# A change to a kernel

A Trainium2 kernel in raw Bass. Each change is traced through the code before it is run; then its result is given, and at the end why.

## The inputs

From the reference program:

~~~python
D_MODEL = 1024
BATCH = 1
SEQ = 1024
DEPTH = 1
DEC_BATCH = 8
DEC_SEQ = 8
PAST_LEN = 2048
PAGE_SIZE = 128
D_MIX = D_MODEL
N_HEADS_ATT = 8
HEAD_DIM_ATT = (D_MIX // 2) // N_HEADS_ATT
ATT_W = N_HEADS_ATT * HEAD_DIM_ATT
N_IDX_HEADS = 4
IDX_DIM = 64
TOP_K_MAX = 256
Q_BLOCK = 128
N_HEADS_GDN = 4
HEAD_DIM_K = 128
HEAD_DIM_V = (D_MIX - ATT_W) // N_HEADS_GDN
GDN_K = N_HEADS_GDN * HEAD_DIM_K
GDN_V = N_HEADS_GDN * HEAD_DIM_V
CONV_W = 4
CONV_CH = 2 * GDN_K + GDN_V
CHUNK = 64
D_FF = 4 * D_MODEL
EPS = 1e-6
SPLIT_SIZES = (ATT_W, ATT_W, ATT_W, N_IDX_HEADS * IDX_DIM, IDX_DIM, N_IDX_HEADS,
               CONV_CH, N_HEADS_GDN, N_HEADS_GDN, GDN_V)
N_IN = 3 * ATT_W + N_IDX_HEADS * IDX_DIM + IDX_DIM + N_IDX_HEADS + CONV_CH + 2 * N_HEADS_GDN + GDN_V
kernel_name = 'hybrid_dsa_gated_deltanet_step'
_drawn_inputs = setup_inputs
def setup_inputs(seed: int = 0) -> dict:
    key = jax.random.key(seed)
    ks = jax.random.split(key, 24)
    f32 = jnp.float32
    nrm = lambda k, shape, s: jax.random.normal(k, shape, f32) * s
    n_pages = PAST_LEN // PAGE_SIZE
    n_used = DEC_BATCH * n_pages
    n_phys = n_used + n_used // 4
    perm = jax.random.permutation(ks[0], n_phys).astype(jnp.int32)
    page_table = perm[:n_used].reshape(DEC_BATCH, n_pages)
    dt = jnp.exp(jax.random.uniform(ks[1], (DEPTH, N_HEADS_GDN), f32, math.log(1e-3), math.log(1e-1)))
    dt_bias = dt + jnp.log(-jnp.expm1(-dt))
    a_log = jnp.log(jax.random.uniform(ks[2], (DEPTH, N_HEADS_GDN), f32, 1.0, 16.0))
    return {
        'x_prompt': nrm(ks[3], (BATCH, SEQ, D_MODEL), 1.0),
        'x_sample': nrm(ks[4], (DEC_BATCH, DEC_SEQ, D_MODEL), 1.0),
        'cache_k': nrm(ks[5], (DEPTH, n_phys, PAGE_SIZE, N_HEADS_ATT, HEAD_DIM_ATT), 1.0),
        'cache_v': nrm(ks[6], (DEPTH, n_phys, PAGE_SIZE, N_HEADS_ATT, HEAD_DIM_ATT), 1.0),
        'cache_kidx': nrm(ks[7], (DEPTH, n_phys, PAGE_SIZE, IDX_DIM), 1.0),
        'state_ssm': nrm(ks[8], (DEPTH, DEC_BATCH, N_HEADS_GDN, HEAD_DIM_K, HEAD_DIM_V), HEAD_DIM_K ** -0.5),
        'state_conv': nrm(ks[9], (DEPTH, DEC_BATCH, CONV_W - 1, CONV_CH), 1.0),
        'page_table': page_table,
        'norm_mix': 1.0 + nrm(ks[10], (DEPTH, D_MODEL), 0.02),
        'w_in': nrm(ks[11], (DEPTH, D_MODEL, N_IN), D_MODEL ** -0.5),
        'conv_w': nrm(ks[12], (DEPTH, CONV_W, CONV_CH), CONV_W ** -0.5),
        'a_log': a_log,
        'dt_bias': dt_bias,
        'norm_gdn_out': 1.0 + nrm(ks[13], (DEPTH, HEAD_DIM_V), 0.02),
        'w_out': nrm(ks[14], (DEPTH, D_MIX, D_MODEL), D_MIX ** -0.5),
        'norm_mlp': 1.0 + nrm(ks[15], (DEPTH, D_MODEL), 0.02),
        'w_up': nrm(ks[16], (DEPTH, D_MODEL, D_FF), D_MODEL ** -0.5),
        'w_down': nrm(ks[17], (DEPTH, D_FF, D_MODEL), D_FF ** -0.5),
        'norm_final': 1.0 + nrm(ks[18], (D_MODEL,), 0.02),
    }
def setup_inputs(seed=0):
    import zlib
    import numpy as np
    out = dict(_drawn_inputs(seed))
    spreads = {}
    factors = {'norm_gdn_out': 6.383, 'norm_mlp': 3.308, 'norm_final': 2.903}
    for name, (base, spread) in spreads.items():
        noise = np.random.default_rng([zlib.crc32(name.encode()), seed]).standard_normal(out[name].shape)
        drawn = base * np.exp(spread * noise) if base else spread * noise
        out[name] = __import__('jax').numpy.asarray(drawn.astype(out[name].dtype))
    for name, factor in factors.items():
        out[name] = (out[name] * factor).astype(out[name].dtype)
    return out
~~~

## The kernel

This version passes the check below. Parts that the changes do not touch are left out, as marked.

~~~python
from contextlib import ExitStack
import numpy as np
import concourse.bass as bass
from concourse import mybir
F32 = mybir.dt.float32
F32R = mybir.dt.float32r
BF16 = mybir.dt.bfloat16
I32 = mybir.dt.int32
ALU = mybir.AluOpType
ACT = mybir.ActivationFunctionType
AX_X = mybir.AxisListType.X
P = 128
# ... lines 13 to 26 left out
G, DK = 4, 128
GW = G * DK
CW = 4
# ... lines 30 to 114 left out
class Kernel:
    def __init__(self, nc, ctx, a):
        self.nc, self.ctx, self.a = nc, ctx, a
        self.in_use = []
        self.stored = {n: nc.alloc_semaphore(name=n + "_stored") for n in STORES}
# ... lines 120 to 142 left out
        self.g_mix = self.view(m.take(KD), KD)
        self.g_mlp = self.view(m.take(KD), KD)
        self.conv_w = self.view(m.take(CF * CW), CF, CW)
        self.gdn_row = self.view(m.take(GW), G, DK)
        self.a_row = self.view(m.take(2 * G), 2 * G)
        self.table = self.view(m.take(DB * NPG), DB * NPG).bitcast(I32)
        self.eps = self.view(m.take(1), 1)
# ... lines 150 to 156 left out
        self.xc_at = m.take(CF * (SEQ + CW - 1))
# ... lines 158 to 193 left out
    def sem(self, name):
        self.in_use.append(self.nc.alloc_semaphore(name=name))
        return self.in_use[-1]
# ... lines 197 to 313 left out
def stage_mixer_projection(k):
# ... lines 315 to 323 left out
    m = Map(k.hT_at)
    k.scP = [None] * NT
    sc_at = {}
    for t in range(FIRST_SEL, NT):
        sc_at[t] = m.take((t + 1) * P)
        k.scP[t] = k.view(sc_at[t], (t + 1) * P)
    sc_at[NT] = m.take(LS)
    scS = k.view(sc_at[NT], LS)
    k.sc_words = lambda t, w: k.view(sc_at[t], w)
    tap_at = m.at
    rel = [k.view(m.take(512), 512) for _ in range(2)]
    qi_dup = k.view(m.take(NI * 2 * DI), NI, 2 * DI)
    NTAP = 6
    c_pieces = [(0, 384), (384, 384), (768, 256)]
    tap = [k.view(tap_at + j * 384, 384) for j in range(NTAP)]
    assert tap_at + NTAP * 384 <= LASTING
    xc = k.view(k.xc_at, CF, SEQ + CW - 1)
    m = Map(k.xc_at)
    qiT = k.view(m.take(2 * TOK), 2, TOK)
    kiT = k.view(m.take(SEQ), SEQ)
    pages = [k.view(m.take(NPG // 2 * DI), NPG // 2, DI) for _ in range(4)]
    kT = [k.view(m.take(NPG // 4 * PAGE), NPG // 4, PAGE) for _ in range(4)]
    qiB = k.view(m.take(DB * NI * DS), DB, NI * DS)
    kiN = k.view(m.take(NS), NS)
    wi_s = k.view(m.take(NI), NI)
    w_pick = [k.view(m.take(NI), NI) for _ in range(2)]
    w_row = k.view(m.take(2), 2)
    stage_at = k.low_at - 2 * TOK - 2 * SEQ
    assert m.at <= stage_at
    m = Map(k.xc_at + 2 * TOK + SEQ + 4 * (NPG // 2) * DI)
    bf_stage = k.view(m.take(NC_COLS - F_COLS), NC_COLS - F_COLS)
    assert m.at <= stage_at
    m = Map(k.hT_at)
    x_in = [k.view(m.take(D), D) for _ in range(3)]
    xn = [k.view(m.take(D), D) for _ in range(2)]
    sqr = k.view(m.take(D), D)
    tmp = [[k.view(m.take(512), 4, P) for _ in range(2)] for _ in range(2)]
    stat = k.view(m.take(3 * (NT + 1)), 3, NT + 1)
    assert m.at <= LASTING
    stage = [k.view(stage_at + i * TOK, TOK) for i in range(2)]
    stage_t = [k.view(stage_at + 2 * TOK + i * SEQ, NT, P) for i in range(2)]
    m = Map(k.low_at)
    raw = k.view(m.take(KD * P), KD, P)
    w_half = k.view(m.take(NT * NI), NT, NI)
    smp = [k.view(m.take(NS), NS) for _ in range(2)]
    order = (7, 4, 2, 6, 5, 3)
    top = Threshold(k, [(P, k.scP[t]) for t in order] + [(NS, scS)], m.at)
    assert top.end <= k.split
    PROMPT, SAMPLE = list(range(NT - FIRST_SEL)), [NT - FIRST_SEL]
    LANES = (PROMPT[0:3], PROMPT[3:6])
    names = ("w_hi", "w_lo", "made", "kept", "turned", "turn_kept", "dup", "halved",
             "p_made", "p_relued", "p_summed", "s_prep", "s_prep_pe", "s_turned", "s_kept", "s_made", "s_relued", "s_summed", "s_drained",
             "masked", "tapped", "added", "silued")
    (w_hi, w_lo, made, kept, turned, turn_kept, dup, halved,
     p_made, p_relued, p_summed, s_prep, s_prep_pe, s_turned, s_kept, s_made, s_relued, s_summed, s_drained,
     masked, tapped, added, silued) = (k.sem("fr_" + n) for n in names)
    raw_landed, landed = k.ix_landed[0], k.kidx_landed
    NX = NT + 1
    loaded = k.sems("norm_loaded", 3)
    x_names = ("squared", "rooted", "rstd", "normed", "turned", "kept", "rounded", "rest")
    squared, rooted, scaled, normed, x_turned, x_kept, rounded, rest = (k.sem("norm_" + n) for n in x_names)
    ident_landed, gain_landed, const_landed, eps_set = (k.sem("const_" + n) for n in ("ident_landed", "gain_landed", "landed", "eps"))
    n_const = 2 + 1 + CW + G + 2 + 1
    out_f, out_t = [k.stored["mix0"], k.stored["mix1"]], [k.stored["mix2"], k.stored["mix3"]]
    out_ix = k.stored["kidx"]
    seq = [(n, j) for j in range(3) for n in range(2)] + [(n, j) for n in range(2, NF) for j in range(3)]
    kept_at, made_at, count = {}, {}, 0
    for s, (n, j) in enumerate(seq):
        count += 1 + (tiles[n][0] == "c" and j != 1)
        kept_at[n, j], made_at[n, j] = count, s + 1
    turns = lambda s: [] if s < 6 else [(0, s - 6), (1, s - 6)] if s < 9 else [(seq[s][0] - 1, seq[s][1])]
    turn_no, count = {}, 0
    for n, (kind, *_) in enumerate(tiles):
        for j in range(3):
            if j == 2 or kind in TURNED or kind == "ki":
                turn_no[n, j] = count
                count += 1
    f_sent = lambda n: sum(1 for i in range(n % 2, n + 1, 2) if tiles[i][0] in ("q", "k"))
    t_sent = lambda n: sum(1 for i in range(n % 2, n + 1, 2) if tiles[i][0] in TURNED)
    items = [(t, c, min(512, (t + 1) * P - c), f)
             for f in range(2) for t in range(FIRST_SEL, NT) for c in range(0, (t + 1) * P, 512)]
    P_AT = 8
    prompt_items = lambda s: [i for i in (2 * (s - P_AT), 2 * (s - P_AT) + 1) if 0 <= i < len(items)]
    PREP_AT = P_AT + -(-len(items) // 2)
    S_AT = PREP_AT + 1
    S_STEP = 5
    OWN_AT = S_AT + 4 * S_STEP
    LAST, EARLY = 3 * NF - 1, 12
    FIRST_PIECES = {4: (0, 1), 7: (2, 3)}
    def due_p(s):
        if s < OWN_AT + 2:
            return max(0, (s + 1 - PREP_AT) * EARLY // (OWN_AT + 2 - PREP_AT))
        return EARLY + min(Threshold.PASSES - EARLY, (s - OWN_AT - 1) * (Threshold.PASSES - EARLY) // (LAST - OWN_AT - 2))
    def due_s(s):
        return max(0, min(Threshold.PASSES, (s - OWN_AT - 1) * Threshold.PASSES // (LAST - OWN_AT - 2)))
    NH = NI * DS
    def load_pages(q, x):
        half, g, bb = x // 8, x // 4 % 2, x % 4
        if x >= 4:
            q.wait_ge(s_turned, x - 3)
        for p in range(NPG // 2):
            at = (4 * g + bb) * NPG + half * (NPG // 2) + p
            page = q.value_load(k.table[0:1, at:at + 1], min_val=0, max_val=a["cache_kidx"].shape[1] - 1)
            q.dma_start(pages[x % 4][:, p, :], a["cache_kidx"][0, bass.ds(page, 1), :, :].rearrange("a p d -> p (a d)")).then_inc(landed[x % 4], 16)
    with nc.Block() as block:
        @block.sync
        def _(sp):
            w = a["w_in"][0].rearrange("(k p) n -> p k n", p=P)
            def load(n):
                kind, f, off, cols = tiles[n]
                sp.wait_ge(w_lo, n)
                sp.dma_start(raw, w[:, :, off:off + P]).then_inc(raw_landed, 16)
            ident_at, ident_w = CONST_AT["ident"]
# ... lines 437 to 442 stand in the diff
            sp.dma_start(bf_stage, a["const"][:, F_COLS:NC_COLS]).then_inc(const_landed, 16)
            sp.dma_start(k.table[0:1, :], a["page_table"].rearrange("b n -> (b n)").rearrange("(a n) -> a n", a=1)).then_inc(const_landed, 16)
            for t in range(3, NX):
                sp.wait_ge(normed, t - 2)
                sp.dma_start(x_in[t % 3][0:rows_of(t), :], k.load_x(t)).then_inc(loaded[t % 3], 16)
                if t == 3:
# ... lines 449 to 464 stand in the diff
                if n == 2:
                    sp.wait_ge(turn_kept, turn_no[0, 2] + 2)
                    sp.dma_start(a["new_kidx_prompt"][0, 0].rearrange("(t p) d -> p t d", p=P), k.kiwi[:, :, 0:DI]).then_inc(out_ix, 16)
                    sp.dma_start(a["new_kidx_sample"][0].rearrange("b t d -> (b t) d"), k.psI[0:NS, IX_KI:IX_KI + DI]).then_inc(out_ix, 16)
                if n == 3:
                    sp.wait_ge(const_landed, 16 * n_const)
                    for x in range(2):
                        load_pages(sp, x)
                for s in range(3 * n, 3 * n + 3):
                    y, u = divmod(s - S_AT, S_STEP)
                    if 0 <= y < 3 and u == 0:
                        for bb in range(2):
                            load_pages(sp, 4 * (y + 1) + bb)
            sp.wait_ge(out_ix, 32)
        @block.gpsimd
        def _(pool):
            def send_staged(n):
                kind, f, _, _ = tiles[n]
                pool.wait_ge(kept, kept_at[n, 2])
                pool.dma_start(a[kind + "_T"][f * P:(f + 1) * P, :], stage[n % 2][:, 0:SEQ]).then_inc(out_f[n % 2], 16)
            def send_turned(n):
                kind, f, _, _ = tiles[n]
                pool.wait_ge(turn_kept, turn_no[n, 1] + 2)
                rows = a["z"] if kind == "z" else a[f"new_{kind}_prompt"][0, 0].rearrange("t h d -> t (h d)")
                pool.dma_start(rows.rearrange("(t p) n -> p t n", p=P)[:, :, f * P:(f + 1) * P], stage_t[n % 2]).then_inc(out_t[n % 2], 16)
            def add_taps(f, c):
                i = 3 * f + c
                w = c_pieces[c][1]
                for j in range(1, CW):
                    pool.wait_ge(tapped, CW * i + j + 1)
                    if j > 1:
                        pool.wait_ge(added, (CW - 1) * i + j - 1)
                    acc = tap[CW * i % NTAP][:, 0:w]
                    pool.tensor_tensor(acc, acc, tap[(CW * i + j) % NTAP][:, 0:w], ALU.add).then_inc(added, 1)
            def low(n):
# ... lines 500 to 507 stand in the diff
                    part, cols = slice(4 * half, 4 * half + 4), slice(t * P, t * P + r)
                    pool.wait_ge(rounded, 2 * t + half + 1)
                    pool.tensor_tensor(k.f_lo[:, part, cols], tmp[t % 2][half][:, :, 0:r], k.f_hi[:, part, cols], ALU.subtract).then_inc(rest, 1)
                if t == 0:
                    low(0)
                if t == 3:
                    low(1)
            for n in range(NF + 1):
                if n and n + 1 < NF:
                    low(n + 1)
                if n == 0:
                    pool.wait_ge(kept, kept_at[0, 2])
                    for lo in (0, DI):
                        pool.dma_start(kiT[lo:lo + DI, :], stage[0][0:DI, 0:SEQ]).then_inc(dup, 16)
                if n == 3:
                    pool.wait_ge(const_landed, 16 * n_const)
                    for x in range(2, 4):
                        load_pages(pool, x)
                if n and tiles[n - 1][0] in TURNED:
                    send_turned(n - 1)
                if n < NF and tiles[n][0] in ("q", "k"):
                    send_staged(n)
                if n > FIRST_C:
                    for j in range(3):
                        add_taps(n - 1 - FIRST_C, j)
                for s in range(3 * n, 3 * n + 3):
                    y, u = divmod(s - S_AT, S_STEP)
                    if 0 <= y < 3 and u == 1:
                        for bb in range(2, 4):
                            load_pages(pool, 4 * (y + 1) + bb)
            for i in range(2):
                last = FIRST_C - 1 - (FIRST_C - 1 - i) % 2
                pool.wait_ge(out_f[i], 16 * f_sent(last))
                pool.wait_ge(out_t[i], 16 * t_sent(last))
        @block.tensor
        def _(pe):
            def product(n, j):
                kind, f, off, cols = tiles[n]
                at, w = pieces[j]
                s = made_at[n, j] - 1
                if j == 0:
                    pe.wait_ge(w_lo, n + 1)
                if n == 0:
                    pe.wait_ge(rest, 2 * (-(-(at + w) // P)))
                if s >= NB:
                    pe.wait_ge(kept, kept_at[seq[s - NB]])
                for c in range(KD):
                    last = split_product(pe, k.psum[s % NB][0:cols, 0:w], (k.fw_hi[:, n % 2, c, 0:cols], k.fw_lo[:, n % 2, c, 0:cols]),
                                         (k.f_hi[:, c, at:at + w], k.f_lo[:, c, at:at + w]), c == 0, c == KD - 1)
                last.then_inc(made, 1)
            def turn(n, j):
                if (n, j) not in turn_no:
                    return
                kind, f, off, cols = tiles[n]
                if turn_no[n, j]:
                    pe.wait_ge(turn_kept, turn_no[n, j] + 1 if n else turn_no[n, j])
                pe.wait_ge(kept, kept_at[n, 2])
                bank = k.psum[NB]
                if j < 2:
                    for i in range(4):
                        t = 4 * j + i
                        last = pe.transpose(bank[:, i * cols:(i + 1) * cols], stage[n % 2][0:cols, t * P:(t + 1) * P], k.c["ident"][0:cols, 0:cols])
                else:
                    src = (smp[n % 2] if kind == "c" else qiT[:, f, SEQ:TOK] if kind == "qi" else stage[n % 2][0:cols, SEQ:TOK])
                    last = pe.transpose(bank[0:NS, 0:cols], src, k.c["ident"][0:cols, 0:cols])
                last.then_inc(turned, 1)
            def prompt_scores(i):
                t, c, w, f = items[i]
                if i == 0:
                    pe.wait_ge(dup, 32)
                if (t, c) == (FIRST_SEL, 0):
                    pe.wait_ge(kept, kept_at[1 + f, 2])
                if i >= 2:
                    pe.wait_ge(p_summed, 2 * (i - 1))
                for par in range(2):
                    rows = slice(par * DI, (par + 1) * DI)
                    pe.matmul(k.psum[4 + 2 * (i % 2) + par][:, 0:w], qiT[rows, f, t * P:(t + 1) * P], kiT[rows, c:c + w],
                              start=True, stop=True).then_inc(p_made, 1)
# ... lines 586 to 595 left out
            def sample_turn(y, bb):
                x = 4 * y + bb
                pe.wait_ge(landed[bb], 16 * (NPG // 2) * (y + 1))
# ... lines 599 to 636 left out
            for t in range(NX):
                r = rows_of(t)
                pe.wait_ge(normed, t + 1)
                if t == 0:
                    pe.wait_ge(ident_landed, 16)
# ... lines 642 to 674 left out
        def _(act):
# ... lines 676 to 681 left out
            def keep(n, j):
# ... lines 683 to 687 left out
                if kind == "c":
                    if j == 0:
                        if f == 0:
                            act.wait_ge(masked, len(PROMPT) + 1)
                        if f == (stage_at - k.xc_at) // (SEQ + CW - 1):
                            for i in range(2):
                                last = FIRST_C - 1 - (FIRST_C - 1 - i) % 2
                                act.wait_ge(out_f[i], 16 * f_sent(last))
                                act.wait_ge(out_t[i], 16 * t_sent(last))
                        act.activation(xc[:, f, 0:CW - 1], k.eps.to_broadcast([P, CW - 1]), ACT.Copy, scale=0.0).then_inc(kept, 1)
                    if j < 2:
                        act.copy(xc[:, f, CW - 1 + at:CW - 1 + at + w], bank[:, 0:w]).then_inc(kept, 1)
                    else:
                        act.copy(xc[:, f, CW - 1 + at:CW - 1 + SEQ], bank[:, 0:SEQ - at]).then_inc(kept, 1)
                        act.copy(smp[n % 2], bank[:, SEQ - at:w]).then_inc(kept, 1)
                elif kind == "qi":
                    act.copy(qiT[:, f, at:at + w], bank[:, 0:w]).then_inc(kept, 1)
                else:
                    if j == 0 and n - 2 >= 0:
                        if tiles[n - 2][0] in ("q", "k"):
                            act.wait_ge(out_f[n % 2], 16 * f_sent(n - 2))
                        elif tiles[n - 2][0] == "ki":
                            act.wait_ge(dup, 32)
                    if n == 4 and j == 0:
                        act.wait_ge(dup, 32)
                    act.activation(stage[n % 2][0:cols, at:at + w], bank[0:cols, 0:w], ACT.Copy,
                                   scale=HD ** -0.5 if kind == "q" else 1.0).then_inc(kept, 1)
            def keep_turned(n, j):
                if (n, j) not in turn_no:
                    return
                kind, f, off, cols = tiles[n]
                act.wait_ge(turned, turn_no[n, j] + 1)
                bank = k.psum[NB]
                if kind == "ki" and j < 2:
                    act.copy(k.kiwi[:, 4 * j:4 * j + 4, :], bank[:, 0:4 * cols].rearrange("p (t c) -> p t c", t=4)).then_inc(turn_kept, 1)
                elif kind == "ki":
                    act.copy(k.psI[0:NS, IX_KI:IX_KI + DI], bank[0:NS, 0:DI]).then_inc(turn_kept, 1)
                    act.copy(k.psI[0:NS, IX_WI:IX_W], bank[0:NS, DI:cols]).then_inc(turn_kept, 1)
                elif j < 2:
                    if j == 0 and n - 2 >= 0 and tiles[n - 2][0] in TURNED:
                        act.wait_ge(out_t[n % 2], 16 * t_sent(n - 2))
                    act.copy(stage_t[n % 2][:, 4 * j:4 * j + 4, :].rearrange("p t c -> p (t c)"), bank[:, :]).then_inc(turn_kept, 1)
                else:
                    dst = {"qi": k.psI, "q": k.psA, "k": k.psA[:, AW:], "v": k.psA[:, 2 * AW:], "z": k.psZ, "c": k.psC}[kind]
                    act.copy(dst[0:NS, f * P:(f + 1) * P], bank[0:NS, 0:P]).then_inc(turn_kept, 1)
            def relu(i):
                t, c, w, f = items[i]
                for par in range(2):
                    bank = k.psum[4 + 2 * (i % 2) + par]
                    act.wait_ge(p_made, 2 * i + par + 1)
                    act.activation(bank[:, 0:w], bank[:, 0:w], ACT.Relu).then_inc(p_relued, 1)
            def keep_page(y, bb):
                x = 4 * y + bb
                act.wait_ge(s_turned, x + 1)
                if y:
                    act.wait_ge(s_made, 2 * y)
                act.copy(kT[bb].rearrange("p a n -> p (a n)"), k.psum[4 + bb % 2][:, :]).then_inc(s_kept, 1)
            def taps(f, c):
                i = 3 * f + c
                at, w = c_pieces[c]
                act.wait_ge(kept, kept_at[FIRST_C + f, 2])
                for j in range(CW):
                    before = CW * i + j - NTAP
                    if before >= 0 and before % CW:
                        act.wait_ge(added, (CW - 1) * (before // CW) + before % CW)
                    elif before >= 0:
                        act.wait_ge(silued, before // CW + 1)
                    act.activation(tap[(CW * i + j) % NTAP][:, 0:w], xc[:, f, at + j:at + j + w], ACT.Copy, scale=k.conv_w[:, f, j:j + 1]).then_inc(tapped, 1)
            def silu(f, c):
                i = 3 * f + c
                at, w = c_pieces[c]
                act.wait_ge(added, (CW - 1) * (i + 1))
                act.activation(xc[:, f, at:at + w], tap[CW * i % NTAP][:, 0:w], ACT.Silu).then_inc(silued, 1)
            def length(t):
                r = rows_of(t)
                act.wait_ge(loaded[t % 3], 16 * (t // 3 + 1))
                if t:
                    act.wait_ge(squared, t)
                act.activation(sqr[0:r, :], x_in[t % 3][0:r, :], ACT.Square, accum_out=stat[0:r, 0, t:t + 1]).then_inc(squared, 1)
                act.wait_ge(squared, t + 1)
                if t == 0:
                    act.wait_ge(eps_set, 1)
                act.activation(stat[0:r, 1, t:t + 1], stat[0:r, 0, t:t + 1], ACT.Sqrt, scale=1.0 / D, bias=k.eps[0:r, :]).then_inc(rooted, 1)
            def high_x(t):
                r = rows_of(t)
                for half in range(2):
                    act.wait_ge(x_kept, 2 * t + half + 1)
                    act.copy(k.f_hi[:, 4 * half:4 * half + 4, t * P:t * P + r], tmp[t % 2][half][:, :, 0:r]).then_inc(rounded, 1)
            length(0)
            for t in range(NX):
                if t + 1 < NX:
                    length(t + 1)
                high_x(t)
                if t == 0:
                    high(0)
                if t == 3:
                    high(1)
                if t == 7:
                    for s in FIRST_PIECES[4]:
                        keep(*seq[s])
            for s in range(2, 3 * NF):
                n, j = seq[s]
                keep(n, j)
                if s == 4:
                    high(2)
                if s >= 6 and j == 0 and n + 1 < NF:
                    high(n + 1)
                for tn, tj in turns(s):
                    keep_turned(tn, tj)
                for i in prompt_items(s):
                    relu(i)
                y, u = divmod(s - S_AT, S_STEP)
                if 0 <= y < 4 and u < 2:
                    keep_page(y, 2 * u)
                    keep_page(y, 2 * u + 1)
                if n > FIRST_C:
                    f = n - 1 - FIRST_C
                    if 3 * f + j:
                        silu((3 * f + j - 1) // 3, (3 * f + j - 1) % 3)
                    taps(f, j)
            keep_turned(NF - 1, 2)
            for i in range(3 * (CF - 1), 3 * CF):
# ... lines 810 to 813 left out
        def _(dve):
# ... lines 815 to 830 left out
                dve.wait_ge(turn_kept, turn_no[2, 2] + 2)
                for i in range(2):
                    last = dve.tensor_copy(qi_dup[0:NS, :, i * DI:(i + 1) * DI], k.psI[0:NS, 0:NI * DI].rearrange("p (h d) -> p h d", h=NI))
                last = dve.tensor_scalar(wi_s[0:NS, :], k.psI[0:NS, IX_WI:IX_WI + NI], DI ** -0.5 * NI ** -0.5, None, ALU.mult)
                last.then_inc(s_prep, 1)
            def sample_lay():
                dve.wait_ge(s_prep_pe, 1)
                dve.tensor_copy(qiB.rearrange("p b (h q) -> p b h q", h=NI),
                                k.psum[7][:, 0:NI * NS].rearrange("p (h b q) -> p b h q", h=NI, b=DB)).then_inc(s_prep, 1)
                dve.tensor_copy(kiN[0:DI, :], k.psum[7][0:DI, NI * NS:(NI + 1) * NS]).then_inc(s_prep, 1)
                for g in range(2):
                    at = (NI + 1) * NS + g * NI
                    dve.tensor_tensor(w_pick[g], k.psum[7][:, at:at + NI], k.c["head_ix"], ALU.mult).then_inc(s_prep, 1)
                dve.wait_ge(s_prep, 5)
                for g in range(2):
                    dve.reduce_sum(w_row[:, g:g + 1], w_pick[g], AX_X).then_inc(s_prep, 1)
            def sample_relu(y):
                g = y % 2
                dve.wait_ge(s_prep, 7)
                for par in range(2):
                    dve.wait_ge(s_made, 2 * y + par + 1)
                    if y:
                        dve.wait_ge(s_summed, 2 * (y - 1) + par + 1)
                    dve.tensor_scalar(rel[par], k.psum[4 + par][:, :], 0.0, w_row[:, g:g + 1], ALU.max, ALU.mult).then_inc(s_relued, 1)
            def sample_drain(half):
                dve.wait_ge(s_summed, 4 * (half + 1))
                for par in range(2):
                    dst = scS[0:NS, 0:PAST].rearrange("q (j r n) -> q r j n", r=2, n=PAGE)[:, par, 4 * half:4 * half + 4, :]
                    dve.tensor_copy(dst, k.psum[6 + par][0:NS, :].rearrange("q (j n) -> q j n", j=4)).then_inc(s_drained, 1)
            def own_relu():
                for g in range(2):
                    dve.wait_ge(s_made, 8 + g + 1)
                    dve.wait_ge(s_summed, 8)
                    dve.tensor_scalar(rel[g][:, 0:NS], k.psum[4 + g][:, 0:NS], 0.0, w_row[:, g:g + 1], ALU.max, ALU.mult).then_inc(s_relued, 1)
            def own_scores():
                dve.wait_ge(s_summed, 10)
                dve.tensor_tensor(scS[0:NS, PAST:LS], k.psum[6][0:NS, 0:NS], k.c["score_new"][0:NS, :], ALU.add).then_inc(masked, 1)
            def norm(t):
                r = rows_of(t)
                dve.wait_ge(rooted, t + 1)
                dve.reciprocal(stat[0:r, 2, t:t + 1], stat[0:r, 1, t:t + 1]).then_inc(scaled, 1)
                if t >= 2:
                    dve.wait_ge(x_turned, t - 1)
                dve.wait_ge(scaled, t + 1)
                dve.tensor_scalar(xn[t % 2][0:r, :], x_in[t % 3][0:r, :], stat[0:r, 2, t:t + 1], None, ALU.mult).then_inc(normed, 1)
            def keep_x(t):
                r = rows_of(t)
                dve.wait_ge(x_turned, t + 1)
                if t == 0:
                    dve.wait_ge(gain_landed, 16)
                if t >= 2:
                    dve.wait_ge(rest, 2 * (t - 1))
                for half in range(2):
                    src = k.psum[4 + 2 * (t % 2) + half][:, :].rearrange("p (f n) -> p f n", f=4)[:, :, 0:r]
                    g = k.g_mix[:, 4 * half:4 * half + 4].unsqueeze(2).to_broadcast([P, 4, r])
                    dve.tensor_tensor(tmp[t % 2][half][:, :, 0:r], src, g, ALU.mult).then_inc(x_kept, 1)
            dve.memset(k.eps, EPS).then_inc(eps_set, 1)
            norm(0)
            for t in range(NX):
# ... lines 890 to 896 stand in the diff
                dve.tensor_copy(k.b[name], bf_stage[:, at - F_COLS:at - F_COLS + w])
            done_p = done_s = 0
            for s in range(3 * NF):
                n, j = seq[s]
                if s == 8:
                    dve.wait_ge(turn_kept, turn_no[0, 1] + 1)
                    dve.tensor_scalar(w_half, k.kiwi[:, :, DI:DI + NI], DI ** -0.5 * NI ** -0.5, None, ALU.mult).then_inc(halved, 1)
                    dve.wait_ge(halved, 1)
                for i in prompt_items(s):
                    sum_heads(i)
                if s == PREP_AT - 1:
                    sample_prep()
                if s == PREP_AT:
                    sample_lay()
                y, u = divmod(s - S_AT, S_STEP)
                if 0 <= y < 4 and u == 2:
                    sample_relu(y)
                if 0 <= y < 4 and u == 3 and y % 2:
                    sample_drain(y // 2)
                if s == OWN_AT:
                    own_relu()
                if s == OWN_AT + 1:
                    own_scores()
                if s == PREP_AT:
                    dve.wait_ge(masked, len(PROMPT))
                if s == OWN_AT + 2:
                    dve.wait_ge(masked, len(PROMPT) + 1)
                while done_p < due_p(s):
                    for i, lane in enumerate(LANES):
                        top.tally_lane(dve, lane, done_p)
                        if i or done_p:
                            top.choose_lane(dve, LANES[1 - i], done_p - (1 - i))
                    done_p += 1
                    if done_p == Threshold.PASSES:
                        top.choose_lane(dve, LANES[1], done_p - 1)
                while done_s < due_s(s):
                    top.tally_lane(dve, SAMPLE, done_s)
                    top.choose_lane(dve, SAMPLE, done_s)
                    done_s += 1
            sem = k.sem("fr_finish")
            n = top.finish(dve, PROMPT, k.banks[:, 4 * 512:4 * 512 + SEQ], sem, 0)
            top.finish(dve, SAMPLE, k.banks[:, 4 * 512:4 * 512 + LS // 2], sem, n)
    k.begin_middle_part()
def stage_conv(k):
    nc, a = k.nc, k.a
    xc = k.view(k.xc_at, CF, SEQ + CW - 1)
    n_all = NT + 1
    m = Map(k.spare_at)
    k.qkvS = k.view(m.take(CF * NS), CF, NS)
    k.gates = k.view(m.take(4 * n_all * G), 4, n_all * G)
    k.small_at = m.at
    m = Map(k.free_at)
    k.lengths = L = Lengths(k)
    state = k.view(m.take(CC), CC)
    tail = k.view(m.take(CC), CC)
    xs = k.view(m.take(CF * DB * (DS + CW - 1)), CF * DB, DS + CW - 1)
    tap = [k.view(m.take(CF * NS), CF * DB, DS) for _ in range(2)]
    ab = k.view(m.take(n_all * 2 * G), n_all, 2 * G)
# ... lines 955 to 957 left out
    landed, out_sem = k.sem("cv_landed"), k.stored["conv"]
    turned, tails, laid = k.sem("cv_turned"), k.sem("cv_tails"), k.sem("cv_laid")
# ... lines 960 to 962 left out
    with nc.Block() as block:
# ... lines 964 to 968 left out
        def _(sp):
            sp.dma_start(k.view(k.z_at, NT, GW), a["z"].rearrange("(t p) n -> p t n", p=P)).then_inc(z_landed, 16)
            sp.dma_start(state[0:DB * (CW - 1), :], a["state_conv"][0].rearrange("b j c -> (b j) c")).then_inc(landed, 16)
            n = 0
            for b in range(DB):
                sp.dma_start(a["new_conv_sample"][0, b], k.psC[b * DS + DS - CW + 1:(b + 1) * DS, :]).then_inc(out_sem, 16)
# ... lines 975 to 977 left out
            sp.dma_start(a["new_conv_prompt"][0, 0], tail[0:CW - 1, :]).then_inc(out_sem, 16)
# ... lines 979 to 981 left out
        def _(pe):
            for f in range(CF):
                last = pe.transpose(k.psum[f // 4][0:CW - 1, (f % 4) * P:(f % 4 + 1) * P], xc[:, f, SEQ:SEQ + CW - 1], k.c["ident"])
            for f in range(CF):
                last = pe.transpose(k.psum[4 + f // 6][:, (f % 6) * NS:(f % 6 + 1) * NS], k.psC[0:NS, f * P:(f + 1) * P], k.c["ident"][0:NS, 0:NS])
            pe.wait_ge(landed, 16)
            n = DB * (CW - 1)
# ... lines 989 to 995 left out
        def _(act):
            act.wait_ge(turned, 1)
            for i in range(3):
                act.copy(tail[0:CW - 1, i * 512:(i + 1) * 512], k.psum[i][0:CW - 1, :]).then_inc(tails, 1)
# ... lines 1000 to 1002 left out
            act.activation(alog, k.a_row[:, 0:G], ACT.Exp).then_inc(gate_s, 1)
# ... lines 1004 to 1016 left out
        def _(dve):
# ... lines 1018 to 1023 left out
            dve.tensor_tensor(w[0], ab[:, :, 0:G], k.a_row[:, G:2 * G].unsqueeze(1).to_broadcast([P, n_all, G]), ALU.add).then_inc(gate_v, 1)
            dve.wait_ge(turned, 1)
            dve.tensor_copy(xs[:, :, 0:CW - 1], k.psum[3][:, 0:CF * DB * (CW - 1)].rearrange("p (f j) -> p f j", j=CW - 1)).then_inc(laid, 1)
            for i in range(2):
                dve.tensor_copy(xs[:, i * 6 * DB:(i + 1) * 6 * DB, CW - 1:], k.psum[4 + i][:, 0:6 * NS].rearrange("p (f j) -> p f j", j=DS)).then_inc(laid, 1)
# ... lines 1029 to 1037 left out
            dve.wait_ge(laid, 3)
# ... lines 1039 to 1041 left out
            for j in range(CW):
                wj = k.conv_w[:, :, j:j + 1].unsqueeze(3).to_broadcast([P, CF, DB, DS])
# ... lines 1044 to 1052 left out
def gdn_view(k, t, part):
    if t == NT:
        return k.qkvS[:, part * G:(part + 1) * G, :]
    return k.view(k.xc_at, CF, SEQ + CW - 1)[:, part * G:(part + 1) * G, t * P:(t + 1) * P]
class Lengths:
    KEY_ROW = 32
    def __init__(self, k):
        xc = k.view(k.xc_at, CF, SEQ + CW - 1)
# ... lines 1061 to 1072 left out
        self.eps = k.view(m.take(1), 1)
# ... lines 1074 to 1076 left out
    def prepare(self, dve):
        for part in range(2):
            dve.memset(self.pick[part], 0.0).then_inc(self.zeroed, 1)
        dve.memset(self.eps[0:self.KEY_ROW, :], EPS * DK).then_inc(self.zeroed, 1)
        dve.memset(self.eps[self.KEY_ROW:2 * self.KEY_ROW, :], EPS).then_inc(self.zeroed, 1)
# ... lines 1082 to 1094 left out
    def take_root(self, act, bank, w):
        act.activation(self.root[0:self.rows, 0:w], bank[0:self.rows, 0:w], ACT.Sqrt, bias=self.eps[0:self.rows, :]).then_inc(self.rooted, 1)
# ... lines 1097 to 1099 left out
def stage_l2norm(k, gates):
# ... lines 1101 to 1106 left out
    with nc.Block() as block:
        @block.gpsimd
        def _(pool):
# ... lines 1110 to 1113 left out
            for i in range(NT):
                pool.wait_ge(z_silu, i // 2 + 1)
                zi = z[:, i * GW:(i + 1) * GW]
                pool.tensor_tensor(zi, zi, k.gdn_row.rearrange("p h d -> p (h d)"), ALU.mult)
            pool.wait_ge(z_silu, 5)
            pool.tensor_tensor(k.psZ[0:NS, :], k.psZ[0:NS, :], k.gdn_row[0:NS].rearrange("p h d -> p (h d)"), ALU.mult)
# ... lines 1120 to 1361 left out
def stage_scan(k):
# ... lines 1363 to 1382 left out
    landed, out_sem = k.sem("sc_landed"), k.stored["ssm"]
# ... lines 1384 to 1386 left out
    with nc.Block() as block:
        @block.sync
        def _(sp):
            sp.dma_start(S0, a["state_ssm"][0].rearrange("b h k v -> k (b h) v")).then_inc(landed, 16)
# ... lines 1391 to 1396 left out
        def _(pe):
# ... lines 1398 to 1406 left out
            for t in range(NT):
# ... lines 1408 to 1416 left out
                if t == 0:
                    pe.wait_ge(landed, 16)
# ... lines 1419 to 1447 left out
        def _(act):
            for t in range(n_all):
                r = rows_of(t)
                act.wait_ge(sm, t + 1)
                act.activation(stat[0:r, 1, t * G:(t + 1) * G], stat[0:r, 0, t * G:(t + 1) * G], ACT.Sqrt, scale=1.0 / DK, bias=k.eps[0:r, :]).then_inc(root, 1)
# ... lines 1453 to 1535 left out
        it, c, b2 = self.units[n]
# ... lines 1537 to 1545 left out
def stage_prompt_attention(k):
# ... lines 1547 to 1567 left out
    names = ("laid", "scores", "max", "low", "exp", "inv", "wide", "turned", "kept_dve", "kept_act", "values", "out")
    laid, scores, maxed, lowered, exped, inverted, widened, turned, kept_v, kept_a, made, out = (k.sem("pa_" + n) for n in names)
# ... lines 1570 to 1582 left out
    with nc.Block() as block:
# ... lines 1584 to 1594 left out
        def _(pool):
            pool.memset(second[:, 0:P], 0.0).then_inc(laid, 1)
            pool.tensor_copy(second[:, P:2 * P], k.b["attn_causal"]).then_inc(laid, 1)
# ... lines 1598 to 1680 left out
        def _(dve):
            def maxes(n):
# ... lines 1683 to 1685 left out
                if n == 0:
                    dve.wait_ge(laid, 2)
# ... lines 1688 to 1726 left out
def stage_sample_attention(k):
# ... lines 1728 to 1743 left out
    names = ("zero", "prep_pe", "prep", "k_turned", "kept_act", "kept_dve", "qk", "scores", "copied", "max", "exp", "inv",
             "p_turned", "p_kept", "v_used", "out", "out_kept", "o_turned", "laid")
    (zero, prep_pe, prep, k_turned, kept_a, kept_v, qk, scores, copied, maxed, exped, inverted, p_turned,
     p_kept, v_used, out, out_kept, o_turned, laid) = (k.sem("sa_" + n) for n in names)
    loads = k.stream.units
    PG = NCH + 1
    with nc.Block() as block:
# ... lines 1751 to 1764 left out
        def _(pe):
# ... lines 1766 to 1807 left out
            def turn_weights(it, g):
                n = it * PG + g
                if g == 0:
                    pe.wait_ge(exped, it + 1)
                    if it:
                        pe.wait_ge(laid, 8 * it)
# ... lines 1814 to 1900 left out
        def _(dve):
# ... lines 1902 to 1916 left out
            def lay_output(it):
                dve.wait_ge(o_turned, it + 1)
                for h in range(H):
# ... lines 1920 to 1922 left out
                    dve.tensor_copy(dst, src).then_inc(laid, 1)
# ... lines 1924 to 1957 left out
def stage_output_projection(k):
# ... lines 1959 to 1986 left out
    with (nc.sbuf_tensor("op_raw", [P, RING, D], F32) as raw, nc.sbuf_tensor("op_w_hi", [P, RING, D], F32R) as whi,
# ... lines 1988 to 2031 left out
        def _(act):
# ... lines 2033 to 2039 left out
            def length(t):
# ... lines 2041 to 2046 left out
                act.activation(stat[0:r, 1, t:t + 1], stat[0:r, 0, t:t + 1], ACT.Sqrt, scale=1.0 / D, bias=k.eps[0:r, :]).then_inc(rooted, 1)
# ... lines 2048 to 2066 left out
        def _(dve):
# ... lines 2068 to 2081 left out
            def keep(t):
# ... lines 2083 to 2086 left out
                for half in range(2):
                    part = slice(4 * half, 4 * half + 4)
                    src = k.psum[NP + half][:, :].rearrange("p (f n) -> p f n", f=4)[:, :, 0:r]
                    g = k.g_mlp[:, part].unsqueeze(2).to_broadcast([P, 4, r])
# ... lines 2091 to 2117 left out
def stage_mlp(k):
# ... lines 2119 to 2130 left out
    gain_landed, summed, rooted, inv, done = (k.sem("fn_" + n) for n in ("gain_landed", "summed", "rooted", "inv", "done"))
# ... lines 2132 to 2135 left out
    with ExitStack() as ctx:
# ... lines 2137 to 2148 left out
        def _(sp):
# ... lines 2150 to 2159 left out
            sp.dma_start(gain, a["norm_final"].rearrange("(a n) -> a n", a=1).partition_broadcast(P).rearrange("p a n -> p (a n)")).then_inc(gain_landed, 16)
# ... lines 2161 to 2203 left out
        def _(act):
# ... lines 2205 to 2237 left out
            for t in range(NT + 1):
# ... lines 2239 to 2245 left out
                act.activation(stat[0:r, 1, t:t + 1], stat[0:r, 0, t:t + 1], ACT.Sqrt, scale=1.0 / D, bias=k.eps[0:r, :]).then_inc(rooted, 1)
        @block.vector
        def _(dve):
# ... lines 2249 to 2254 left out
            def final(t):
                r = rows_of(t)
                if t == 0:
                    dve.wait_ge(gain_landed, 16)
# ... lines 2259 to 2293 left out
_INS = ["x_prompt", "x_sample", "cache_k", "cache_v", "cache_kidx", "state_ssm", "state_conv", "page_table",
        "norm_mix", "w_in", "conv_w", "a_log", "dt_bias", "norm_gdn_out", "w_out", "norm_mlp", "w_up",
        "w_down", "norm_final"]
_OUTS = [("y_prompt", (1, SEQ, D)), ("y_sample", (DB, DS, D)),
         ("new_k_prompt", (1, 1, SEQ, H, HD)), ("new_v_prompt", (1, 1, SEQ, H, HD)), ("new_kidx_prompt", (1, 1, SEQ, DI)),
         ("new_ssm_prompt", (1, 1, G, DK, DK)), ("new_conv_prompt", (1, 1, CW - 1, CC)),
         ("new_k_sample", (1, DB, DS, H, HD)), ("new_v_sample", (1, DB, DS, H, HD)), ("new_kidx_sample", (1, DB, DS, DI)),
         ("new_ssm_sample", (1, DB, G, DK, DK)), ("new_conv_sample", (1, DB, CW - 1, CC))]
# ... lines 2302 to 2344 left out
~~~

## The check

Each version is built for the chip and then run in the instruction-level simulator with its race detector on. The run must end, and the outputs must be finite and agree with the reference within bounds. A version can fail by a data race, a semaphore race, a deadlock, NaN or inf, wrong values, a read of memory that it has not written, or a refusal by the build. The simulator fills memory that was never written with NaN and refuses most reads of bytes that still belong to an earlier tile.

## Change 1, to the kernel above

~~~diff
--- before.py
+++ after.py
@@ -437,6 +437,9 @@
             sp.dma_start(k.c["ident"], a["const"][:, ident_at:ident_at + ident_w]).then_inc(ident_landed, 16)
             for t in range(3):
                 sp.dma_start(x_in[t], k.load_x(t)).then_inc(loaded[t], 16)
+                if t == 0:
+                    with nc.allow_non_contiguous_dma(reason="small parameters laid over partitions"):
+                        sp.dma_start(k.g_mix, a["norm_mix"].rearrange("a (k p) -> p (a k)", p=P)).then_inc(gain_landed, 16)
             sp.dma_start(raw[:, :, 0:DI + NI], w[:, :, OFF_KI:OFF_KI + DI + NI]).then_inc(raw_landed, 16)
             sp.dma_start(raw[:, :, DI + NI:DI + NI + 2 * G], w[:, :, OFF_A:OFF_A + 2 * G]).then_inc(raw_landed, 16)
             sp.dma_start(k.view(ident_w, F_COLS - ident_w), a["const"][:, ident_w:F_COLS]).then_inc(const_landed, 16)
@@ -449,16 +452,14 @@
                     load(1)
                 if t == 6:
                     load(2)
-                if t == 4:
-                    with nc.allow_non_contiguous_dma(reason="small parameters laid over partitions"):
-                        sp.dma_start(k.g_mlp, a["norm_mlp"].rearrange("a (k p) -> p (a k)", p=P)).then_inc(const_landed, 16)
-                        for j in range(CW):
-                            sp.dma_start(k.conv_w[:, :, j], a["conv_w"][0, j, :].rearrange("(f p) -> p f", p=P)).then_inc(const_landed, 16)
-                if t == 5:
-                    for h in range(G):
-                        sp.dma_start(k.gdn_row[:, h, :], a["norm_gdn_out"].partition_broadcast(P).rearrange("p a n -> p (a n)")).then_inc(const_landed, 16)
-                    sp.dma_start(k.a_row[:, 0:G], a["a_log"].partition_broadcast(P).rearrange("p a n -> p (a n)")).then_inc(const_landed, 16)
-                    sp.dma_start(k.a_row[:, G:2 * G], a["dt_bias"].partition_broadcast(P).rearrange("p a n -> p (a n)")).then_inc(const_landed, 16)
+            with nc.allow_non_contiguous_dma(reason="small parameters laid over partitions"):
+                sp.dma_start(k.g_mlp, a["norm_mlp"].rearrange("a (k p) -> p (a k)", p=P)).then_inc(const_landed, 16)
+                for j in range(CW):
+                    sp.dma_start(k.conv_w[:, :, j], a["conv_w"][0, j, :].rearrange("(f p) -> p f", p=P)).then_inc(const_landed, 16)
+            for h in range(G):
+                sp.dma_start(k.gdn_row[:, h, :], a["norm_gdn_out"].partition_broadcast(P).rearrange("p a n -> p (a n)")).then_inc(const_landed, 16)
+            sp.dma_start(k.a_row[:, 0:G], a["a_log"].partition_broadcast(P).rearrange("p a n -> p (a n)")).then_inc(const_landed, 16)
+            sp.dma_start(k.a_row[:, G:2 * G], a["dt_bias"].partition_broadcast(P).rearrange("p a n -> p (a n)")).then_inc(const_landed, 16)
             for n in range(1, NF):
                 if n + 2 < NF:
                     load(n + 2)
@@ -500,8 +501,6 @@
                 pool.wait_ge(w_hi, n + 1)
                 cols = tiles[n][3]
                 pool.tensor_tensor(k.fw_lo[:, n % 2, :, 0:cols], raw[:, :, 0:cols], k.fw_hi[:, n % 2, :, 0:cols], ALU.subtract).then_inc(w_lo, 1)
-            with nc.allow_non_contiguous_dma(reason="small parameters laid over partitions"):
-                pool.dma_start(k.g_mix, a["norm_mix"].rearrange("a (k p) -> p (a k)", p=P)).then_inc(gain_landed, 16)
             for t in range(NX):
                 r = rows_of(t)
                 for half in range(2):
@@ -890,7 +889,7 @@
                 if t + 1 < NX:
                     norm(t + 1)
                 keep_x(t)
-            dve.wait_ge(const_landed, 16 * n_const)
+            dve.wait_ge(const_landed, 16 * 3)
             dve.tensor_copy(k.b["ident"], k.c["ident"])
             for name in BF_CONST[1:]:
                 at, w = CONST_AT[name]
~~~

### Trace

1. The diff, hunk by hunk.
 - Sync queue, first hunk: adds the load of `k.g_mix` after `x_in[0]`, incrementing `gain_landed` by 16.
 - Sync queue, second hunk: the loads of `k.g_mlp`, `k.conv_w` (CW), `k.gdn_row` (G) and `k.a_row` (2), all on `const_landed`, leave the `t == 4` and `t == 5` branches and go after the `t` loop.
 - Pool queue, third hunk: the old `k.g_mix` load is removed.
 - Vector queue, fourth hunk: `dve.wait_ge(const_landed, 16 * n_const)` becomes `16 * 3`, before the bf16 constants are copied from `k.c["ident"]` and `bf_stage`.

2. Hunk 1, the moved gain load. The destination is `k.g_mix`, [128, 8] fp32 in SBUF; the source is a DRAM view with 4-byte runs inside `allow_non_contiguous_dma`. It has about 1024 short descriptors over 128 partitions. With k = 16 engines that is about 64 each, far below the 65,535 that the Trainium skill on DMA gives as the limit for the SP queue. A plain DMA without a cast is legal from SP.

3. Who reads `g_mix`, and after what? `keep_x(0)` runs `dve.wait_ge(gain_landed, 16)` before `dve.tensor_tensor(tmp..., src, g, ALU.mult)`. Only one DMA in the printed code raises `gain_landed` here, before and after the change, so 16 means the whole load. The read is ordered. The removed Pool lines carried no wait, so nothing else leaves with them. This hunk closes at `dve.wait_ge(gain_landed, 16)`.

4. Total on `const_landed`. `n_const = 2 + 1 + CW + G + 2 + 1` = 2+1+4+4+2+1 = 14. The increments: constants `k.view(ident_w, F_COLS - ident_w)` 1, `bf_stage` 1, `k.table` 1, `g_mlp` 1, `conv_w` 4, `gdn_row` 4, `a_row` 2, which gives 14. The full value is 224. SP and Pool still wait for `16 * n_const` at `n == 3`, after SP has issued all 14. The moved loads are issued before SP's `for n in range(1, NF)`, so its own wait at `n == 3` can be met. No deadlock comes from the move: the `t` loop waits on `normed` up to 6 (t = 8), and `load(1)` and `load(2)` wait on `w_lo` 1 and 2. DVE produces `normed` in its loop before it reaches the `const_landed` wait, and Pool produces `w_lo`.

5. Later readers of the small parameters. ACT's `taps` reads `k.conv_w` with no wait of its own on `const_landed`. Did the weaker DVE wait remove its order? ACT's first "c" keep does `act.wait_ge(masked, len(PROMPT) + 1)`, value 7. DVE's seventh `masked` is in `own_scores`, behind `s_summed` 10. `own_relu`, on the way, waits `s_summed` 8, which depends on the sampled pages: PE's `sample_turn` waits `landed[bb]`, and both queues load those pages only after `wait_ge(const_landed, 16 * n_const)`. So `conv_w` has landed before ACT reads it. `g_mlp`, `gdn_row` and `a_row` are read in later stages, with the 224 waits of SP and Pool ahead of the end of this block. These readers close at SP's and Pool's wait.

6. The new DVE wait. The three transfers it means are the F constants, `bf_stage` and the table, the first three on this semaphore in SP's order. The question is whether 48 can be reached by anything else. SP issues eleven more DMAs on the same semaphore after the `t` loop. For them to be excluded, either their issue must follow DVE's wait, or the first three must be known complete before they are issued.

7. SP's waits between the table load and the `g_mlp` load, traced by hand: t = 3 waits `normed` 1, t = 4 waits 2, a middle trip t = 6 waits 4, and the last, t = 8, waits 6. `load(1)` waits `w_lo` 1 and `load(2)` waits `w_lo` 2. What do those imply about the constants? `normed` n needs `rooted`, `scaled` and `x_turned`. The printed transpose loop takes `ident_landed`, a separate semaphore for the identity, and `rest` takes `gain_landed`. `w_lo` comes from `raw` through `w_hi`, fed by `raw_landed`. None of the printed links waits on `const_landed`. SP itself has no wait on it until `n == 3`, for 224.

8. Time on the DVE side. DVE's wait comes after `keep_x(8)`. SP's last requirement in the loop is `normed` 6, and `norm(5)` supplies it, several trips before the end of DVE's loop. So SP may issue the eleven loads well before DVE stands at the wait.

9. Can the eleven fill the count? The Trainium skill on DMA states that completion is not FIFO per issuing engine, and that on HWDGE the sequencer writes the remaining 16 − k at once while each used engine adds 1 as its share lands. So increments of `g_mlp` and `conv_w` may stand in for those of the table load. The same skill page warns of exactly this for two DMAs in flight on one semaphore and asks for one semaphore per in-flight slot. Same-queue order therefore does not close this.

10. In the old version 224 was the sum of all increments, so no subset could meet it. With 48 out of 224, many subsets can.

11. Do other partial counts on shared semaphores suggest that order is established some other way? `landed[x % 4]` waits 16·8·(y+1), and reloading waits on `s_turned`; `loaded[t % 3]` is reloaded only after `normed`, which follows the wait on it; `raw_landed` is reloaded only after `w_lo`. Each gates new increments on the consumer. `const_landed` has no such gate for the eleven.

12. Weighing. The `g_mix` move is sound, the total of 14 is unchanged, there is no new hang, and the later parameter readers stay ordered. The fault is `dve.wait_ge(const_landed, 16 * 3)`: eleven other unordered DMA completions can satisfy it. It exists on every schedule as an ambiguous wait. The forecast is a semaphore race at this wait.

Verdict before the run: it fails with a semaphore race (chance of passing: 10 in 100).

### Result

The version failed with a semaphore race.

~~~text
SemaphoreRace: DVE (I-6445) waits for semaphore $157 const_landed >= 48, which can be met by SP (I-61) (incremented it to 48) and also by SP (I-88) (incremented it to 224): on hardware the wait may pass after either.
~~~

## Trying a fix

Step 9 found it: I-61, likely the table load, brings `const_landed` to 48, while I-88 belongs to the eleven loads that end at 224. Nothing orders those after DVE's I-6445 or after the first three. An SP wait for 48 before `k.g_mlp` supplies that order.

~~~diff
--- before.py
+++ after.py
@@ -453,4 +453,5 @@
                 if t == 6:
                     load(2)
+            sp.wait_ge(const_landed, 16 * 3)
             with nc.allow_non_contiguous_dma(reason="small parameters laid over partitions"):
                 sp.dma_start(k.g_mlp, a["norm_mlp"].rearrange("a (k p) -> p (a k)", p=P)).then_inc(const_landed, 16)
~~~

SP now issues the eleven loads only after all three counted DMAs have landed, so neither wait for 48 can be met by a later load. The three were issued before the new wait, so it cannot deadlock, and the total stays 224 for the waits at `n == 3`. The remaining risk is a left-out reader that relied on DVE's old wait for 224; the printed readers of `conv_w` stay ordered through the page loads and `masked`. Chance of passing: 91 in 100.

The patched version passed the check.

The run bears out the cause: with the eleven loads held behind SP's wait for 48, the check passes. The later readers named in the forecast also pass; the patched version was not run on a chip. The patch cures the fault and keeps every hunk of the change. `load(3)` now stands behind the wait. A separate semaphore for the eleven would avoid that.

## Why change 1 failed

An increment that a `wait_ge` did not count is harmless when it is ordered after the wait, or after the increments that the wait counted. Issue order on one queue gives neither: the Trainium skill's DMA page says that transfers finish without order and that a later DMA's increments can fill the count. The old wait was for the sum of all increments, so no subset could meet it.

The trace in hindsight. The forecast was right. Steps 6 to 9 decided it; step 6 also named the order that the patched version supplies, the first three known complete before the eleven are issued. The recount agrees: 2+1+4+4+2+1 = 14, 224 in all. Step 7's account of `w_hi` and the norm transposes rested partly on left-out lines, and step 5's on the left-out PE scores.

To carry over. When a wait on a shared DMA semaphore is lowered to a partial count, list every increment of that semaphore and check that each one outside the intended set is held back until the wait has passed or until the intended set has landed; otherwise give the sets separate semaphores.
